# A change to a kernel

A Trainium2 kernel in raw Bass. Each change is traced through the code before it is run; then its result is given, and at the end why.

## The inputs

From the reference program:

~~~python
D_MODEL = 1024
BATCH = 1
SEQ = 256
DEPTH = 1
MEM_LEN = 256
HEAD_DIM = 64
LRU_WIDTH = D_MODEL // 2
LRU_BLOCKS = 8
LRU_BLOCK_W = LRU_WIDTH // LRU_BLOCKS
CONV_W = 4
LRU_C = 8.0
MOBA_HEADS = 4
MOBA_WIDTH = MOBA_HEADS * HEAD_DIM
MOBA_BLOCK = 256
MOBA_TOPK = 3
Q_CHUNK = 128
MEM_HEADS = 4
MEM_WIDTH = MEM_HEADS * HEAD_DIM
MIX_WIDTH = LRU_WIDTH + MOBA_WIDTH + MEM_WIDTH
IN_WIDTH = 2 * LRU_WIDTH + 3 * MOBA_WIDTH + MEM_WIDTH
D_FF = ((8 * D_MODEL // 3 + 127) // 128) * 128
NORM_EPS = 1e-6
DEPTH_2 = 2
CHUNK = 64
Q_BLOCK = 128
EPS = 1e-6
MAX_OFFSET = 4096
HG_HEADS = 4
HG_DK = 128
HG_DV = 128
HG_WIDTH = HG_HEADS * HG_DV
MLA_HEADS = 8
MLA_NOPE = 64
MLA_ROPE = 32
MLA_V = 64
MLA_Q_LORA = 384
MLA_KV_LORA = 256
MLA_DQK = MLA_NOPE + MLA_ROPE
MLA_WIDTH = MLA_HEADS * MLA_V
ROPE_BASE = 10000.0
N_EXPERTS = 16
N_GROUPS = 4
EXPERTS_PER_GROUP = N_EXPERTS // N_GROUPS
TOPK_GROUPS = 1
TOP_K = 2
D_EXPERT = 512
IN_COLS = int(sum(IN_SIZES))
_drawn_inputs = setup_inputs
def setup_inputs(seed=0):
    out = dict(first_inputs(seed))
    for name, value in second_inputs(seed + 1).items():
        if name != "x":
            out[name + "_2"] = value
    return out
def setup_inputs(seed=0):
    import zlib
    import numpy as np
    out = dict(_drawn_inputs(seed))
    spreads = {}
    factors = {'ffn1_norm': 3.167,
     'mix_norm': 4.784,
     'mem_norm': 8.0,
     'lru_a_b': 27.211,
     'lru_x_b': 21.348,
     'moba_q_norm': 6.528,
     'moba_k_norm': 4.124,
     'mem_q_norm': 5.165,
     'mem_k_norm': 8.0,
     'ffn2_norm': 3.191,
     'norm1_g_2': 4.068,
     'hg_lb_logits_2': 4.631,
     'hg_norm_g_2': 29.069,
     'q_norm_g_2': 21.704,
     'kv_norm_g_2': 19.268,
     'final_g_2': 8.724,
     'lru_conv_b': 3.359,
     'norm2_g_2': 8.0,
     'router_bias_2': 8.0}
    for name, (base, spread) in spreads.items():
        noise = np.random.default_rng([zlib.crc32(name.encode()), seed]).standard_normal(out[name].shape)
        drawn = base * np.exp(spread * noise) if base else spread * noise
        out[name] = __import__('jax').numpy.asarray(drawn.astype(out[name].dtype))
    for name, factor in factors.items():
        out[name] = (out[name] * factor).astype(out[name].dtype)
    return out
~~~

## The kernel

This version passes the check below. Parts that the changes do not touch are left out, as marked.

~~~python
from contextlib import ExitStack
import numpy as np
import concourse.bass as bass
from concourse import mybir
F32 = mybir.dt.float32
F32R = mybir.dt.float32r
I32 = mybir.dt.int32
U8 = mybir.dt.uint8
ALU = mybir.AluOpType
ACT = mybir.ActivationFunctionType
AX = mybir.AxisListType
P = 128
SEQ = 256
T = SEQ // P
D = 1024
KC = D // P
# ... lines 17 to 21 left out
DFF = 2816
LAYERS = 2
HGH, DK = 4, 128
QL, KVL, ROPE, NOPE, MV = 384, 256, 32, 64, 64
MH = 8
DQK = NOPE + ROPE
NE, NG, EPG, DE = 16, 4, 4, 512
CHUNK = 64
FB = 256
RING = 6
TILE = 2048
LEVELS = [1, 2, 4, 8, 16, 32, 64, 128]
NEG = -1.0e30
MISC = QL + KVL + ROPE
# ... lines 36 to 50 left out
def build(nc, a):
    ctx = ExitStack()
    with ctx:
# ... lines 54 to 57 left out
        bank = [ctx.enter_context(nc.psum_tensor(f"bank{i}", [P, 512], F32)) for i in range(8)]
# ... lines 59 to 68 left out
        ident = sb("ident", [P, P])
# ... lines 70 to 94 left out
        def view(at, *shape):
            n = int(np.prod(shape))
            assert at + n <= ARENA, (at, shape)
            v = arena[:, at:at + n]
            if len(shape) == 2:
                v = v.rearrange("p (a b) -> p a b", b=shape[1])
            if len(shape) == 3:
                v = v.rearrange("p (a b c) -> p a b c", b=shape[1], c=shape[2])
            if len(shape) == 4:
                v = v.rearrange("p (a b c d) -> p a b c d", b=shape[1], c=shape[2], d=shape[3])
            return v
        def rounded(name, at, *shape):
            assert at + int(np.prod(shape)) <= ARENA
            return nc.alloc_sbuf_tensor_at("sb_" + name, [P, *shape], F32R, offset=arena_at + 4 * at)
# ... lines 109 to 121 left out
        mixT = view(0, KC, SEQ)
# ... lines 123 to 134 left out
        MIX_ACC = (bank[1], bank[2], bank[3], bank[5])
# ... lines 136 to 139 left out
        lt = view(2048, LC, SEQ)
# ... lines 141 to 147 stand in the diff
        hg = view(6144, HGH, SEQ)
        hf = view(7168, HGH, SEQ)
        cum = view(8192, HGH * SEQ)
        spans = (view(9216, HGH * SEQ), view(12800, HGH * SEQ))
        hy = view(10240, HGH * SEQ)
        attT = view(11264, 3, HGH, P)
# ... lines 154 to 157 left out
        oaT = view(13312, HGH, SEQ)
# ... lines 159 to 162 left out
        vm = view(20032, T, MH, MV)
        qT96 = view(14336, MH, SEQ)
        kT96 = tuple(z[:, :, :].rearrange("p a (h c) -> p (a h) c", c=SEQ) for z in (small_a, small_b))
# ... lines 166 to 171 stand in the diff
        oa = view(8192, T, 512)
# ... lines 173 to 175 left out
        hgate = xn[:, 0, :].rearrange("p (h s) -> p h s", h=HGH)
# ... lines 177 to 179 left out
        ep = view(6144, HGH * SEQ)
        combT = view(7168, SEQ)[0:NE, :]
        xg_parts = (rounded("xg_hi", 0, KC, PICKS), rounded("xg_lo", 5120, KC, PICKS))
        moe_hi = rounded("moe_hi", 10240, 3, TILE)
# ... lines 184 to 193 left out
        before = view(24096, P)
# ... lines 195 to 203 left out
        acc = bank[0:4]
# ... lines 205 to 237 left out
        stream, place, total = [], {}, 0
# ... lines 239 to 274 left out
            tile(f"w_out{n}", rws(a["w_out"][0], n * FB, 2))
            ada_tiles(0, ADA_SPOTS[5 + spot], ADA_LATER[5 + spot])
        dense("ffn2", a["ffn2_w_in"][0], a["ffn2_w_out"][0])
        for l in range(LAYERS):
# ... lines 279 to 283 left out
            gates = lambda n: tile(f"gates{n}.{l}", cols(w2, 2048 + MISC + n * FB, FB))
# ... lines 285 to 307 left out
        tiles_used = sem("tiles_used")
# ... lines 309 to 317 left out
        SLOT_COUNTS = dict(
            act=(("xg_act", KC), ("moe_hi", 12 * NE), ("xw", 2 * NE - 2), ("m_silu", NE), ("m_hid_hi", NE), ("ye_hi", NE), ("pos_out", NE // 2)),
            pe=(("gathered", KC), ("pos_turned", 1), ("pos_bc", NE // 2), ("w_psum", NE), ("m_hidT", NE), ("scattered", NE)),
# ... lines 321 to 330 left out
        def ring_tile(buf, pos, kind):
# ... lines 332 to 343 stand in the diff
            j0 = 3 if n % 2 else 2
            return j0, (n - j0) // 2
        @block.sync
        def _(sp):
# ... lines 348 to 355 left out
            def load(pos, src, i=0):
                if not (isinstance(i, int) and pos < RING):
                    sp.wait_ge(tiles_used, RING * i + (pos - RING + 1))
# ... lines 359 to 402 left out
        def _(pool):
            done = [0]
            def link(ins):
                done[0] += 1
                ins.then_inc(s["pool_chain"], 1)
                pool.wait_ge(s["pool_chain"], done[0])
# ... lines 409 to 414 left out
            pool.affine_select(out=ident[:, :], in_=ident[:, :], compare_op=ALU.not_equal, fill=1.0,
                               base=0, pattern=[[-1, P]], channel_multiplier=1).then_inc(s["ident"], 1)
# ... lines 417 to 444 left out
            pool.iota(view(0, HGH * SEQ).bitcast(I32), [[1, HGH * SEQ]], base=0, channel_multiplier=0).then_inc(s["patterns"], 1)
# ... lines 446 to 457 left out
        def _(act):
            A = act.activation
            def used(name):
                act.wait_ge(tiles_used, place[name] + 1)
            squares = [0]
            def norm(run, event, count, split=None):
# ... lines 464 to 472 left out
                A(xn[:, 1, :], x[:, 1, :], ACT.Copy, scale=stat[:, 3, 1:2]).then_inc(s["xn"], 1)
# ... lines 474 to 483 left out
            def every_token(l):
                pos0 = place[f"moe.{l}"]
                def step(e, i=0):
                    act.wait_ge(tiles_used, RING * i + (pos0 + tile_of("g1", e) + 1))
# ... lines 488 to 514 left out
            def split(name, after=None, halves=(0, 1)):
                pos, j = place[name], split_no[name]
                act.wait_ge(ring_full[pos % RING], 16 * (pos // RING + 1))
                used(after or split_tiles[j - 2])
                for half in halves:
                    c = slice(half * TILE // 2, (half + 1) * TILE // 2)
                    A(mix_hi(name)[:, c], ring[:, pos % RING, c], ACT.Copy).then_inc(s["mix_hi"], 1)
# ... lines 522 to 527 left out
            def ffn(name, n, base):
                pos0 = place[name]
                def split(i, q):
                    act.wait_ge(ring_full[(pos0 + q) % RING], 16 * i + 16 * ((pos0 + q) // RING + 1))
                    if q >= 2:
                        act.wait_ge(tiles_used, RING * i + (pos0 + q - 1))
                    for half in range(2):
                        c = slice(half * TILE // 2, (half + 1) * TILE // 2)
                        A(w_hi[:, q % 2, c], ring[:, (pos0 + q) % RING, c], ACT.Copy).then_inc(s["w_hi"], 1)
                def silu(i, c):
                    p = c % 2
                    act.wait_ge(tiles_used, RING * i + (pos0 + ffn_pos(n, "gate", c) + 1))
# ... lines 540 to 562 left out
            def sparse(l):
                pos0 = place[f"moe.{l}"]
                def hi(q, i=0):
                    at = pos0 + q
                    act.wait_ge(ring_full[at % RING], 16 * i + 16 * (at // RING + 1))
                    if q >= 3:
                        act.wait_ge(tiles_used, RING * i + (at - 2))
# ... lines 570 to 580 left out
                def silu(e, i=0):
                    act.wait_ge(tiles_used, RING * i + (pos0 + tile_of("g1", e) + 1))
# ... lines 583 to 588 left out
                def ye_high(e, i=0):
                    act.wait_ge(tiles_used, RING * i + (pos0 + tile_of("d1", e) + 1))
                    if e:
                        act.wait_ge(s["scattered"], i + (NE * l + e))
# ... lines 593 to 601 left out
                def window(e, kh, off, i=0):
                    act.wait_ge(tiles_used, RING * i + (pos0 + tile_of("u1" if kh else "g0", e - 1) + 1))
# ... lines 604 to 667 left out
            n1 = DFF // FB
# ... lines 669 to 732 left out
            A(mixT[:, 6:8, :], PT_BANK[1][0][:, :].rearrange("p (a c) -> p a c", a=2), ACT.Copy).then_inc(s["mix_heads"], 1)
            act.wait_ge(s["lru_m2"], 1)
            A(lt[:, :, :], lt[:, :, :], ACT.Sqrt, scale=2.0).then_inc(s["lru_mult"], 1)
            used(f"ada{ADA_SLABS - 1}.0")
            A(ada_rows, bank[0][:, :], ACT.Copy).then_inc(s["ada_rows"], 1)
# ... lines 738 to 740 left out
            for l in range(LAYERS):
                run = l + 1
                tiles = layer_tiles[l]
# ... lines 744 to 777 left out
                def gate_out(n, src):
                    used(f"gates{n}.{l}")
                    A(G[:, :, n // 4, (n % 4) * FB:(n % 4 + 1) * FB],
                      src[:, :].rearrange("p (t c) -> p t c", t=T), ACT.Tanh, scale=0.5).then_inc(s["gates"], 1)
# ... lines 782 to 795 left out
                split(tiles[12])
                for n, L in enumerate(LEVELS):
# ... lines 798 to 802 left out
                    m = HGH * SEQ // (2 * L)
                    dst = hf[:, :, :].rearrange("p h s -> p (h s)").rearrange("p (m two c) -> p m two c", two=2, c=L)
                    span = spans[n % 2].rearrange("p (m two c) -> p m two c", two=2, c=L)
# ... lines 806 to 812 stand in the diff
                            ins = A(qT96[0:DQK, 4 * n + 2 * b:4 * n + 2 * b + 2, :],
                                    T_BANK[b][0:DQK, :].rearrange("p (h c) -> p h c", h=2), ACT.Copy)
                        ins.then_inc(s["mla_qk"], 1)
                    elif n < 4:
                        act.wait_ge(s["mla_turned"], 4 * l + n + 1)
                        for b in range(2):
                            ins = A(kT96[n - 2][0:DQK, 2 * b:2 * b + 2, :],
                                    T_BANK[b][0:DQK, :].rearrange("p (h c) -> p h c", h=2), ACT.Copy)
                        ins.then_inc(s["mla_qk"], 1)
                    elif n < 7:
                        act.wait_ge(s["mla_max"], 3 * l + n - 3)
                        for h in (range(MH), range(4), range(4, MH))[n - 4]:
                            p_, r = (p_first, h) if n == 4 else (p_second, MH + h)
                            ins = A(p_[:, h, :], p_[:, h, :], ACT.Exp, bias=stat[:, 4, r:r + 1],
                                    scale=DQK ** -0.5, accum_out=stat[:, 5, r:r + 1])
                        ins.then_inc(s["mla_exp"], 1)
                act.wait_ge(s["mla_pT"], 3 * l + 1)
                for b in range(2):
                    ins = A(pT_first[:, 4 * b:4 * b + 4, :], T_BANK[b][:, :].rearrange("p (h c) -> p h c", h=4), ACT.Copy)
                ins.then_inc(s["pT_act"], 1)
                if l == 0:
                    used(f"ada{ADA_SLABS - 1}.1")
                    A(ada_rows, bank[3][:, :], ACT.Copy).then_inc(s["ada_rows"], 1)
                act.wait_ge(s["mla_pT"], 3 * l + 2)
# ... lines 837 to 859 stand in the diff
                act.wait_ge(s["logits"], run)
# ... lines 861 to 865 left out
                with act.Else():
                    every_token(l)
                    if l < LAYERS - 1:
                        for name, n in SLOT_COUNTS["act"]:
                            act.sem_inc(s[name], n)
            norm(next(roots), "x", 13)
        @block.tensor
        def _(pe):
            mm, tr = pe.matmul, pe.transpose
# ... lines 875 to 891 left out
            def by_feature(name, out, x_lo, turned=None):
# ... lines 893 to 904 left out
                ins.then_inc(tiles_used, 1)
            def by_token(name, out, x_lo):
# ... lines 907 to 913 left out
                ins.then_inc(tiles_used, 1)
            def rows_parts(name, l_parts, out, start, stop, half_done=None):
                w = (ring_tile(mix_hi(name).unsqueeze(1), 0, 1024), ring_tile(w_lo, place[name], 1024))
                pe.wait_ge(s["mix_lo"], split_no[name] + 1)
                for t in range(T):
                    for kk in range(2):
                        for m, (hp, wp) in enumerate(PARTS):
                            for half in range(2):
                                ins = mm(out[2 * t + half][:, :], l_parts[hp][:, kk, t * P:(t + 1) * P],
                                         w[wp][:, kk, half * 512:(half + 1) * 512],
                                         start=start and kk == 0 and m == 0, stop=stop and kk == 1 and m == 2)
                    if half_done and t == 0:
                        ins.then_inc(s[half_done], 1)
                ins.then_inc(tiles_used, 1)
            def mem_product(name, out):
                pos = place[name]
                landed(pos)
                w = slot_view(pos, FB)
                for t in range(T):
                    for k in range(KC):
# ... lines 934 to 948 stand in the diff
                def rows(kind, e, out, kh, i=0):
                    at = pos0 + tile_of(kind, e)
# ... lines 951 to 957 left out
                    ins.then_inc(tiles_used, 1)
                def down(e, i=0, first=False, last=False):
# ... lines 960 to 979 left out
            def ffn(name, n, base, turned):
                pos0 = place[name]
# ... lines 982 to 986 left out
                def first(i, c, early=False):
# ... lines 988 to 990 left out
                    for b, kind in enumerate(("gate", "up")):
# ... lines 992 to 1002 left out
                        ins.then_inc(tiles_used, 1)
# ... lines 1004 to 1016 stand in the diff
                for c in range(1, j0):
# ... lines 1018 to 1024 left out
            def sparse(l):
                pos0 = place[f"moe.{l}"]
# ... lines 1027 to 1040 left out
                def rows(kind, e, out, kh, i=0):
# ... lines 1042 to 1049 left out
                    ins.then_inc(tiles_used, 1)
# ... lines 1051 to 1058 left out
                def down(e, i=0):
# ... lines 1060 to 1062 left out
                    for kh, kind in enumerate(("d0", "d1")):
                        w = parts(kind, e, 1024, i)
                        for kk in range(2):
                            for m, (hp, wp) in enumerate(PARTS):
                                for half in range(2):
                                    ins = mm(bank[6 + half][:, :], h[hp][:, 2 * kh + kk, :], w[wp][:, kk, half * 512:(half + 1) * 512],
                                             start=kh == 0 and kk == 0 and m == 0, stop=kh == 1 and kk == 1 and m == 2)
                        ins.then_inc(tiles_used, 1)
                def scatter(e, i=0, first=False, last=False):
# ... lines 1072 to 1082 stand in the diff
                    for j in range(4):
                        ins = tr(bank[4][:, j * P:(j + 1) * P], hid[:, j * P:(j + 1) * P], ident[:, :])
# ... lines 1085 to 1124 left out
                with pe.Fori(0, NE - 2) as i:
                    expert(2, i)
                    scatter(1, i)
                    turn_hidden(2, i)
                down(NE - 1)
                scatter(NE - 1, last=True)
            def ada(l, m, out):
                pos = place[f"ada{m}.{l}"]
                landed(pos)
                w = slot_view(pos, FB)
# ... lines 1135 to 1139 left out
                ins.then_inc(tiles_used, 1)
            def ada_turn(l, out):
                pe.wait_ge(s["ada_rows"], l + 1)
                pe.wait_ge(s["small_in"], 1)
                for q in range(4):
                    ins = mm(out[:, 12 * q:12 * q + 12], ada_rows[:, q * P:(q + 1) * P], group_sum[:, :], start=True, stop=True)
# ... lines 1146 to 1151 left out
            pe.wait_ge(s["ident"], 1)
# ... lines 1153 to 1160 left out
            n1 = DFF // FB
            ffn("ffn1", n1, 0, 0)
            pe.wait_ge(s["product"], n1)
# ... lines 1164 to 1258 left out
            pe.wait_ge(s["mix_heads"], 1)
# ... lines 1260 to 1266 stand in the diff
            pe.wait_ge(s["mod"], 1)
            ffn("ffn2", n1, n1, 2)
            pe.wait_ge(s["x"], 6)
            for l in range(LAYERS):
# ... lines 1271 to 1295 left out
                for n in range(2):
# ... lines 1297 to 1303 left out
                    ins.then_inc(tiles_used, 1)
                pe.wait_ge(s["gates"], 8 * l + 1)
# ... lines 1306 to 1322 left out
                def second_pT(half, out):
                    for n in range(8):
                        ins = tr(out[n // 4][:, (n % 4) * P:(n % 4 + 1) * P],
                                 p_second[:, 4 * half + n // 2, (n % 2) * P:(n % 2 + 1) * P], ident[:, :])
                    ins.then_inc(s["mla_pT"], 1)
                def mla(n):
# ... lines 1329 to 1344 left out
                    else:
                        pe.wait_ge(s["mla_max"], 3 * l + 3)
                        pe.wait_ge(s["mla_p"], 3 * l + 1)
# ... lines 1348 to 1350 left out
                for n in range(8):
                    if n >= 3:
                        pe.wait_ge(s["gates"], 8 * l + n - 2)
# ... lines 1354 to 1362 left out
                    else:
                        pe.wait_ge(s["hy"], 8 * l + n)
                        pe.wait_ge(s["level_added"], 9 * l + n)
                        left = right = hy[:, :].rearrange("p (h s) -> p h s", h=HGH)
                    for t in range(T):
                        for h in range(HGH):
                            ins = mm(bank[4 + t][:, h * P:(h + 1) * P], left[:, h, t * P:(t + 1) * P],
# ... lines 1370 to 1384 stand in the diff
                    mm(bank[4][:, h * P:(h + 1) * P], attT[:, 0, h, :], vh_[:, 0, h, :], start=True, stop=True)
                for h in range(HGH):
                    mm(bank[5][:, h * P:(h + 1) * P], attT[:, 1, h, :], vh_[:, 1, h, :], start=True, stop=False)
                    ins = mm(bank[5][:, h * P:(h + 1) * P], attT[:, 2, h, :], vh_[:, 0, h, :], start=False, stop=True)
# ... lines 1389 to 1397 stand in the diff
                for h in range(MH):
                    o, at = (h % 2) * MV, (h // 2 % 2) * SEQ
                    out = bank[h // 4][o:o + MV, at:at + SEQ]
                    mm(out[:, 0:P], vm[:, 0, h, :], pT_first[:, h, :], start=True, stop=True)
# ... lines 1402 to 1420 stand in the diff
                        ins = tr(bank[4 + k // 2][:, (k % 2) * SEQ + t * P:(k % 2) * SEQ + (t + 1) * P],
                                 merged[:, t, k * P:(k + 1) * P], ident[:, :])
                        if t and k % 2:
                            ins.then_inc(s["mergedT"], 1)
                for n in range(4):
                    pe.wait_ge(s["mT_dve"], 4 * l + n + 1)
                    rows_parts(f"w_out{n}.{l}", [z[:, 2 * n:2 * n + 2, :] for z in mT_parts], acc, n == 0, n == 3,
                               "acc_half" if n == 3 else None)
# ... lines 1429 to 1455 left out
                with pe.Else():
                    for t in range(T):
                        ins = tr(bank[2][0:NE, t * P:(t + 1) * P], rt[:, 15, t * NE:(t + 1) * NE], ident[:, :])
# ... lines 1459 to 1463 left out
                    ins.then_inc(s[f"full_pe.{l}"], 1)
                    pe.wait_ge(s[f"full_act.{l}"], 1)
# ... lines 1466 to 1471 stand in the diff
        def _(v):
            done = [0]
            def link(ins):
                done[0] += 1
                ins.then_inc(s["dve_chain"], 1)
                v.wait_ge(s["dve_chain"], done[0])
            ts, tt, stt, cp = v.tensor_scalar, v.tensor_tensor, v.scalar_tensor_tensor, v.tensor_copy
            M, AD = ALU.mult, ALU.add
            def used(name):
                v.wait_ge(tiles_used, place[name] + 1)
# ... lines 1482 to 1524 left out
            def every_token(l):
                pos0 = place[f"moe.{l}"]
                def step(e, i=0):
                    v.wait_ge(s[f"full_act.{l}"], i + (e + 2))
                    v.wait_ge(tiles_used, RING * i + (pos0 + tile_of("u1", e) + 1))
# ... lines 1530 to 1539 left out
                v.wait_ge(tiles_used, pos0 + 6 * NE)
# ... lines 1541 to 1558 left out
            def split(name):
                pos, j = place[name], split_no[name]
                for half in range(2):
                    v.wait_ge(s["mix_hi"], 2 * j + half + 1)
                    c = slice(half * TILE // 2, (half + 1) * TILE // 2)
                    ins = tt(w_lo[:, pos % RING, c], ring[:, pos % RING, c], mix_hi(name)[:, c].bitcast(F32), ALU.subtract)
                ins.then_inc(s["mix_lo"], 1)
# ... lines 1566 to 1572 left out
            def ffn(name, n, base, between=()):
                pos0 = place[name]
                def split(i, q):
                    for half in range(2):
                        v.wait_ge(s["w_hi"], 2 * RING * i + (2 * (3 * base + q) + half + 1))
                        c = slice(half * TILE // 2, (half + 1) * TILE // 2)
                        slot = (pos0 + q) % RING
                        ins = tt(w_lo[:, slot, c], ring[:, slot, c], w_hi[:, q % 2, c].bitcast(F32), ALU.subtract)
                    ins.then_inc(s["w_lo"], 1)
                def product(i, c):
                    p = c % 2
                    v.wait_ge(s["silu"], 2 * i + (base + c + 1))
                    v.wait_ge(tiles_used, RING * i + (pos0 + ffn_pos(n, "up", c) + 1))
# ... lines 1586 to 1605 left out
                    step(i, j0 + 1)
# ... lines 1607 to 1613 stand in the diff
                    slot = (pos0 + q) % RING
                    for half in range(2):
                        v.wait_ge(s["moe_hi"], 2 * RING * i + (12 * NE * l + 2 * q + half + 1))
                        c = slice(half * TILE // 2, (half + 1) * TILE // 2)
# ... lines 1618 to 1628 left out
                def product(e, i=0):
                    v.wait_ge(s["w_slot"], i + (NE * l + e + 1))
                    v.wait_ge(s["m_silu"], i + (NE * l + e + 1))
                    v.wait_ge(tiles_used, RING * i + (pos0 + tile_of("u1", e) + 1))
# ... lines 1633 to 1636 left out
                def puts(e, i=0):
                    if e:
                        v.wait_ge(s["scattered"], i + (NE * l + e))
# ... lines 1640 to 1670 left out
                cp(sel_r[0:NE, :, :], ident[0:NE, 0:NE].unsqueeze(2).broadcast_to([NE, NE, P])).then_inc(s["posT"], 1)
# ... lines 1672 to 1679 left out
                with v.Fori(0, NE - 2) as i:
# ... lines 1681 to 1699 stand in the diff
                    link(ins)
                    tt(x[:, t, :], x[:, t, :], xn[:, t, :], AD).then_inc(s["x"], 1)
            def modulation(l):
# ... lines 1703 to 1706 left out
                stt(scol[:, l, 0, :], modc[:, l, 8:16], 1.0, col("n1", 8 * l, 8), AD, M)
                stt(scol[:, l, 1, :], modc[:, l, 32:40], 1.0, col("n2", 8 * l, 8), AD, M).then_inc(s["mod"], 1)
                v.wait_ge(s["mod"], l + 1)
# ... lines 1710 to 1741 left out
            def level_masks():
                v.wait_ge(s["patterns"], 2)
                v.wait_ge(s["ident"], 1)
# ... lines 1745 to 1766 left out
            cp(abcol[:, :, :].rearrange("p a b -> p (a b)"), bank[1][:, 0:LAYERS * 48]).then_inc(s["pcol"], 1)
            v.wait_ge(s["pcol"], 1)
            ffn_begin("ffn1", 0)
# ... lines 1770 to 1776 stand in the diff
            cp(qk4[:, 3, :], bank[1][:, :]).then_inc(s["qk_in"], 1)
# ... lines 1778 to 1780 left out
            link(tt(group_sum[:, :], ident[:, 0:12], ident[:, 32:44], AD))
            link(tt(group_sum[:, :], group_sum[:, :], ident[:, 64:76], AD))
            tt(group_sum[:, :], group_sum[:, :], ident[:, 96:108], AD).then_inc(s["small_in"], 1)
# ... lines 1784 to 1889 left out
            link(tt(li[:, :, :], li[:, :, :], lt[:, :, :], M))
# ... lines 1891 to 1905 stand in the diff
                run = l + 1
                normalise_x()
                tiles = layer_tiles[l]
                split(tiles[0])
                turn_parts_biased(3 + l, lambda k: scol[:, l, 0, k:k + 1], lambda k: modc[:, l, k:k + 1])
                split(tiles[1])
                for n in range(2, 9):
                    split(tiles[n])
                v.wait_ge(s["h_act"], 3 * l + 3)
                for h in range(HGH):
# ... lines 1916 to 2014 left out
                for n, L in enumerate(LEVELS):
# ... lines 2016 to 2025 left out
                    y = by(hy[:, :])
# ... lines 2027 to 2033 stand in the diff
                            scores, r0 = p_first, 0
                            for b in range(2):
                                ins = tt(p_first[:, 4 * b:4 * b + 4, :], T_BANK[b][:, :].rearrange("p (h c) -> p h c", h=4),
                                         mla_mask[:, 0:1, 0:P].broadcast_to([P, 4, P]), AD)
                        else:
                            h0 = 4 * (n - 5)
                            scores, r0 = p_second[:, h0:h0 + 4, :], MH + h0
                            for b in range(2):
                                ins = tt(p_second[:, h0 + 2 * b:h0 + 2 * b + 2, :],
                                         T_BANK[b][:, :].rearrange("p (h c) -> p h c", h=2),
# ... lines 2044 to 2046 left out
                    if n >= 5:
# ... lines 2048 to 2051 left out
                        for h in range(width):
                            ins = ts(p_[:, h0 + h, :], p_[:, h0 + h, :], stat[:, 6, r0 + h:r0 + h + 1], None, M)
# ... lines 2054 to 2067 stand in the diff
                link(v.tensor_reduce(stat[:, 0, 0:8], sq.rearrange("p (r c) -> p r c", c=P), AX.X, AD))
                inverse_root(8, DK)
# ... lines 2070 to 2074 left out
                for n in range(2):
# ... lines 2076 to 2081 stand in the diff
                    ins = stt(oaT[:, h, :], bank[2 + h // 2][:, (h % 2) * SEQ:(h % 2 + 1) * SEQ], col("hgn", 4 * l + h),
                              hgate[:, h, :], M, M)
# ... lines 2084 to 2090 stand in the diff
                for t in range(T):
                    for half_ in range(2):
# ... lines 2093 to 2102 stand in the diff
                    link(ins)
                    tt(merged[:, t, :], merged[:, t, :], xn[:, t, :], AD).then_inc(s["merged"], 1)
                for k in range(KC):
                    if k % 2 == 0:
                        v.wait_ge(s["mT_act"], 4 * l + k // 2 + 1)
                    ins = tt(mT_parts[1][:, k, :], bank[4 + k // 2][:, (k % 2) * SEQ:(k % 2 + 1) * SEQ],
# ... lines 2109 to 2120 stand in the diff
                turn(6 + 2 * l, hT, lambda k: scol[:, l, 1, k:k + 1], lambda k: modc[:, l, 24 + k:25 + k])
# ... lines 2122 to 2185 left out
                with v.Else():
# ... lines 2187 to 2197 left out
                    v.sem_inc(s["dve_chain"], KC // 2)
# ... lines 2199 to 2205 stand in the diff
            v.wait_ge(s["final_in"], 16)
            tt(xn[:, :, :], xn[:, :, :], fin.unsqueeze(1).broadcast_to([P, T, D]), M).then_inc(s["out_ready"], 1)
_INS = ["x", "mem", "ffn1_norm", "ffn1_w_in", "ffn1_w_out", "mix_norm", "mem_norm", "w_in", "lru_conv_w", "lru_conv_b",
        "lru_a_w", "lru_a_b", "lru_x_w", "lru_x_b", "lru_lambda", "moba_q_norm", "moba_k_norm", "mem_w_kv",
        "mem_q_norm", "mem_k_norm", "w_out", "ffn2_norm", "ffn2_w_in", "ffn2_w_out", "c_2", "positions_2", "ada_w_2",
# ... lines 2211 to 2225 left out
~~~

## The check

Each version is built for the chip and then run in the instruction-level simulator with its race detector on. The run must end, and the outputs must be finite and agree with the reference within bounds. A version can fail by a data race, a semaphore race, a deadlock, NaN or inf, wrong values, a read of memory that it has not written, or a refusal by the build. The simulator fills memory that was never written with NaN and refuses most reads of bytes that still belong to an earlier tile.

## Change 1, to the kernel above

~~~diff
--- before.py
+++ after.py
@@ -141,7 +141,7 @@
         lt2 = view(3072, LC, SEQ)
         gel = view(5120, LC, SEQ)
         lru_w_all = view(24576, 2, LC, P)
-        ada_rows = view(15360, 512)
+        ada_rows = view(16384, 512)
         G = view(0, T, 2, D)
         hq = view(4096, HGH, SEQ)
         hk = view(5120, HGH, SEQ)
@@ -166,6 +166,7 @@
         ymT_parts = (over("ymT_hi", small_b_at, 4, SEQ), rounded("ymT_lo", 25152, 4, SEQ))
         oaT_parts = (rounded("oaT_hi", 16960, HGH, SEQ), rounded("oaT_lo", 17984, HGH, SEQ))
         mT_parts = (hT_hi, hT_lo_l)
+        tail_hi = rounded("tail_hi", 4096, 2, TILE)
         T_BANK, P_BANK = bank[6:8], (bank[0], bank[2])
         merged = view(16960, T, D)
         diag = view(19008, KC, P)
@@ -332,12 +333,14 @@
             w = buf[:, pos % buf.shape[1], :]
             return w.rearrange("p (k n) -> p k n", n=kind)
         w_in_tiles = [f"w_in{n}" for n in range(8)]
+        TAIL = ("br_b0", "br_b1", "w_out0", "w_out1", "br_a0", "br_a1", "w_out2", "w_out3")
         layer_tiles = [[f"proj{n}.{l}" for n in (0, 1, 6, 7, 2, 3, 4, 5)] + [f"misc{n}.{l}" for n in range(3)]
-                       + [f"gates{n}.{l}" for n in range(8)] + [f"br_b{n}.{l}" for n in range(2)]
-                       + [f"br_a{n}.{l}" for n in range(2)] + [f"w_out{n}.{l}" for n in range(4)] for l in range(LAYERS)]
+                       + [f"gates{n}.{l}" for n in range(8)] + [f"{name}.{l}" for name in TAIL] for l in range(LAYERS)]
         split_tiles = w_in_tiles + layer_tiles[0] + layer_tiles[1]
         split_no = {name: j for j, name in enumerate(split_tiles)}
         def mix_hi(name):
+            if name[:6] in ("w_out0", "w_out1") and "." in name:
+                return tail_hi[:, int(name[5]), :]
             buf = proj_hi if "." in name else w_hi
             return buf[:, split_no[name] % 2, :]
         def loop_shape(n):
@@ -806,7 +809,10 @@
                     after = cum.rearrange("p (m two c) -> p m two c", two=2, c=L) if L == CHUNK else span
                     A(dst[:, :, 1, :], after[:, :, 1, :], ACT.Exp)
                     A(dst[:, :, 0, :], span[:, :, 0, :], ACT.Exp, scale=-1.0).then_inc(s["decay"], 1)
-                    split(tiles[13 + n])
+                    if n < 6:
+                        split(tiles[13 + n])
+                    elif n == 7:
+                        split(f"br_b0.{l}", after=f"gates6.{l}")
                     if n < 2:
                         act.wait_ge(s["mla_turned"], 4 * l + n + 1)
                         for b in range(2):
@@ -837,23 +843,26 @@
                 for b in range(2):
                     ins = A(pT_second[:, 2 * b:2 * b + 2], P_BANK[b][:, :].rearrange("p (h a c) -> p h a c", h=2, a=T), ACT.Copy)
                 ins.then_inc(s["pT_act"], 1)
+                split(f"br_b1.{l}", after=f"gates7.{l}")
                 root(next(roots))
                 act.wait_ge(s["mla_pv"], run)
                 for n in range(2):
                     ins = A(ymT_parts[0][:, 2 * n:2 * n + 2, :], two[n], ACT.Copy)
                 ins.then_inc(s["ymT"], 1)
+                act.wait_ge(s["hg_o"], run)
+                for n in range(2):
+                    split(f"w_out{n}.{l}", after=f"gates7.{l}")
                 act.wait_ge(s["oaT_out"], run)
                 A(oaT_parts[0][:, :, :], oaT[:, :, :], ACT.Copy).then_inc(s["oaT_hi"], 1)
-                for n in range(21, 25):
-                    split(tiles[n])
+                for name, after in (("br_a0", "br_b0"), ("br_a1", "br_b1"), ("w_out2", "br_a0")):
+                    split(f"{name}.{l}", after=f"{after}.{l}")
                 for k in range(KC):
                     if k % 2 == 0:
                         act.wait_ge(s["mergedT"], 4 * l + k // 2 + 1)
                     ins = A(mT_parts[0][:, k, :], bank[4 + k // 2][:, (k % 2) * SEQ:(k % 2 + 1) * SEQ], ACT.Copy)
                     if k % 2:
                         ins.then_inc(s["mT_act"], 1)
-                split(tiles[25])
-                split(tiles[26])
+                split(f"w_out3.{l}", after=f"br_a1.{l}")
                 norm(next(roots), "x", 7 + 4 * l)
                 turn(6 + 2 * l, hT, lambda k: scol[:, l, 1, k:k + 1], lambda k: modc[:, l, 24 + k:25 + k])
                 A(xn_parts[0][:, :, :], xn[:, :, :], ACT.Copy).then_inc(s["xn_hi"], 1)
@@ -934,15 +943,17 @@
                         ins = mm(out[:, t * FB:(t + 1) * FB], memT[:, k, t * P:(t + 1) * P], w[:, k, :],
                                  start=k == 0, stop=k == KC - 1)
                 ins.then_inc(tiles_used, 1)
-            def rows_product(pos, lhs, out, start, stop, i=0):
+            def rows_product(pos, lhs, out, start, stop, i=0, half_done=None):
                 landed(pos, i)
                 w = slot_view(pos, 1024)
-                for kk in range(2):
-                    for t in range(T):
+                for t in range(T):
+                    for kk in range(2):
                         for half in range(2):
                             ins = mm(out[2 * t + half][:, :], lhs[:, kk, t * P:(t + 1) * P],
                                      w[:, kk, half * 512:(half + 1) * 512],
                                      start=start and kk == 0, stop=stop and kk == 1)
+                    if half_done and t == 0:
+                        ins.then_inc(s[half_done], 1)
                 ins.then_inc(tiles_used, 1)
             def every_token(l):
                 pos0 = place[f"moe.{l}"]
@@ -1004,13 +1015,15 @@
                 def second(i, c, start=False, stop=False):
                     pe.wait_ge(s["hidden"], 2 * i + (base + c + 1))
                     w = parts(i, 3 * n - 1 if stop else 3 * c + 4, 1024)
-                    for kk in range(2):
-                        for t in range(T):
+                    for t in range(T):
+                        for kk in range(2):
                             for m, (hp, wp) in enumerate(PARTS):
                                 h = hid_parts[hp][:, c % 2, kk * SEQ + t * P:kk * SEQ + (t + 1) * P]
                                 for half in range(2):
                                     ins = mm(acc[2 * t + half][:, :], h, w[wp][:, kk, half * 512:(half + 1) * 512],
                                              start=start and kk == 0 and m == 0, stop=stop and kk == 1 and m == 2)
+                        if stop and t == 0:
+                            ins.then_inc(s["acc_half"], 1)
                     ins.then_inc(tiles_used, 1)
                 first(0, 0, early=True)
                 j0, turns = loop_shape(n)
@@ -1072,11 +1085,13 @@
                     pe.wait_ge(s["put"], i + (NE * l + e + 1))
                     pe.wait_ge(s["ye_hi"], i + (NE * l + e + 1))
                     pe.wait_ge(s["ye_lo"], i + (NE * l + e + 1))
-                    for hl in range(2):
-                        for t in range(T):
+                    for t in range(T):
+                        for hl in range(2):
                             for half in range(2):
                                 ins = mm(acc[2 * t + half][:, :], put[:, t * P:(t + 1) * P], ye_parts[:, hl, half * 512:(half + 1) * 512],
                                          start=first and hl == 0, stop=last and hl == 1)
+                        if last and t == 0:
+                            ins.then_inc(s["acc_half"], 1)
                     ins.then_inc(s["scattered"], 1)
                 def turn_hidden(e, i=0):
                     pe.wait_ge(s["m_prod"], i + (NE * l + e + 1))
@@ -1260,7 +1275,7 @@
             for spot, n in enumerate((2, 3, 0, 1)):
                 if n == 0:
                     pe.wait_ge(s["mix_lru"], 1)
-                rows_product(place[f"w_out{n}"], mixT[:, 2 * n:2 * n + 2, :], MIX_ACC, n == 2, n == 1)
+                rows_product(place[f"w_out{n}"], mixT[:, 2 * n:2 * n + 2, :], MIX_ACC, n == 2, n == 1, half_done="acc_half" if n == 1 else None)
                 ada_spot(5 + spot)
             ada_turn(0, bank[0])
             turn(4)
@@ -1370,15 +1385,18 @@
                                      right[:, h, t * P:(t + 1) * P], start=True, stop=True)
                     ins.then_inc(s["level"], 1)
                     mla(n)
+                pe.wait_ge(s["gates"], 8 * l + 7)
+                pe.wait_ge(s["mla_p"], 3 * l + 2)
+                second_pT(0, P_BANK)
                 pe.wait_ge(s["hy"], 8 * l + 8)
                 pe.wait_ge(s["level_added"], 9 * l + 8)
                 y = hy[:, :].rearrange("p (h s) -> p h s", h=HGH)
                 for h in range(HGH):
                     ins = mm(bank[4][:, h * P:(h + 1) * P], y[:, h, 0:P], y[:, h, P:SEQ], start=True, stop=True)
                 ins.then_inc(s["level"], 1)
-                pe.wait_ge(s["gates"], 8 * l + 7)
-                pe.wait_ge(s["mla_p"], 3 * l + 2)
-                second_pT(0, P_BANK)
+                pe.wait_ge(s["pT_act"], 2 * l + 1)
+                pe.wait_ge(s["mla_p"], 3 * l + 3)
+                second_pT(1, T_BANK)
                 pe.wait_ge(s["level_added"], 9 * l + 9)
                 vh_ = vh[:, :, :].rearrange("p t (h c) -> p t h c", h=HGH)
                 for h in range(HGH):
@@ -1389,9 +1407,6 @@
                 ins.then_inc(s["hg_o"], 1)
                 if l == 0:
                     ada_turn(1, bank[3])
-                pe.wait_ge(s["pT_act"], 2 * l + 1)
-                pe.wait_ge(s["mla_p"], 3 * l + 3)
-                second_pT(1, T_BANK)
                 pe.wait_ge(s["gates"], 8 * l + 8)
                 pe.wait_ge(s["pT_act"], 2 * l + 2)
                 pe.wait_ge(s["pT_dve"], run)
@@ -1402,19 +1417,21 @@
                     for kb in range(T):
                         ins = mm(out[:, P:SEQ], vm[:, kb, h, :], pT_second[:, h, kb, :], start=kb == 0, stop=kb == T - 1)
                 ins.then_inc(s["mla_pv"], 1)
-                pe.wait_ge(s["mod"], 2)
                 pe.wait_ge(s["oa_rows"], run)
-                for h in range(HGH):
-                    for t in range(T):
-                        ins = tr(bank[2 + h // 2][:, (h % 2) * SEQ + t * P:(h % 2) * SEQ + (t + 1) * P],
-                                 oa[:, t, h * P:(h + 1) * P], ident[:, :])
-                ins.then_inc(s["oaT"], 1)
                 pe.wait_ge(s["ymT_lo"], run)
                 for n in range(2):
                     rows_parts(f"br_b{n}.{l}", [z[:, 2 * n:2 * n + 2, :] for z in ymT_parts], bank[4:8], n == 0, n == 1)
+                    if n == 0:
+                        pe.wait_ge(s["mod"], 2)
+                        for h in range(HGH):
+                            for t in range(T):
+                                ins = tr(bank[2 + h // 2][:, (h % 2) * SEQ + t * P:(h % 2) * SEQ + (t + 1) * P],
+                                         oa[:, t, h * P:(h + 1) * P], ident[:, :])
+                        ins.then_inc(s["oaT"], 1)
                 pe.wait_ge(s["oaT_lo"], run)
                 for n in range(2):
-                    rows_parts(f"br_a{n}.{l}", [z[:, 2 * n:2 * n + 2, :] for z in oaT_parts], acc, n == 0, n == 1)
+                    rows_parts(f"br_a{n}.{l}", [z[:, 2 * n:2 * n + 2, :] for z in oaT_parts], acc, n == 0, n == 1,
+                               "br_half" if n else None)
                 for t in range(T):
                     pe.wait_ge(s["merged"], T * l + t + 1)
                     for k in range(KC):
@@ -1466,6 +1483,7 @@
                     pe.wait_ge(s[f"full_dve.{l}"], 2)
                     every_token(l)
                     if l < LAYERS - 1:
+                        pe.sem_inc(s["acc_half"], 1)
                         for name, n in SLOT_COUNTS["pe"]:
                             pe.sem_inc(s[name], n)
         @block.vector
@@ -1607,7 +1625,6 @@
                 product(0, n - 1)
                 hidden(0, n - 1)
                 split(0, 3 * n - 1)
-                v.wait_ge(tiles_used, pos0 + 3 * n)
             def sparse(l):
                 pos0 = place[f"moe.{l}"]
                 def lo(q, i=0):
@@ -1681,19 +1698,27 @@
                     period(2, 10, i)
                 puts(NE - 1)
                 ye_low(NE - 1)
-                v.wait_ge(s["scattered"], NE * (l + 1))
-            def add_to_x(scale, out=acc):
-                for t in range(T):
+                add_gated_to_x(lambda: v.wait_ge(s["scattered"], NE * (l + 1)))
+            halves = [0]
+            def add_to_x(scale, whole_done, out=acc):
+                halves[0] += 1
+                for t in range(T):
+                    if t:
+                        whole_done()
+                    else:
+                        v.wait_ge(s["acc_half"], halves[0])
                     for half in range(2):
                         xs = x[:, t, half * 512:(half + 1) * 512]
                         ins = stt(xs, out[2 * t + half][:, :], scale, xs, M, AD)
                     ins.then_inc(s["x"], 1)
-            def add_gated_to_x(l=None):
-                for t in range(T):
-                    if l is not None and t == 0:
-                        v.wait_ge(s["acc_half"], l + 1)
-                    elif l is not None:
-                        used(f"w_out3.{l}")
+            def add_gated_to_x(whole_done=None):
+                if whole_done:
+                    halves[0] += 1
+                for t in range(T):
+                    if whole_done and t:
+                        whole_done()
+                    elif whole_done:
+                        v.wait_ge(s["acc_half"], halves[0])
                     for half in range(2):
                         ins = tt(xn[:, t, half * 512:(half + 1) * 512], acc[2 * t + half][:, :],
                                  gbc[:, half * 512:(half + 1) * 512], M)
@@ -1770,7 +1795,7 @@
             turn_parts(1, 0, gain("ffn1"))
             n1 = DFF // FB
             ffn("ffn1", n1, 0)
-            add_to_x(0.5)
+            add_to_x(0.5, lambda: v.wait_ge(tiles_used, place["ffn1"] + 3 * n1))
             v.wait_ge(s["x"], 2)
             normalise_x()
             used("mem_kv0")
@@ -1891,15 +1916,14 @@
             link(v.tensor_tensor_scan(lt_flat, lt2[:, :, :].rearrange("p c s -> p (c s)"),
                                       li[:, :, :].rearrange("p c s -> p (c s)"), 0.0, M, AD))
             tt(mixT[:, 0:4, :], lt[:, :, :], gel[:, :, :], M).then_inc(s["mix_lru"], 1)
-            used("w_out1")
-            add_to_x(1.0, MIX_ACC)
+            add_to_x(1.0, lambda: used("w_out1"), MIX_ACC)
             v.wait_ge(s["x"], 4)
             normalise_x()
             modulation(0)
             ffn_begin("ffn2", n1)
             turn_parts(4, 2, gain("ffn2"))
             ffn("ffn2", n1, n1, (rope_angles, level_masks))
-            add_to_x(0.5)
+            add_to_x(0.5, lambda: v.wait_ge(tiles_used, place["ffn2"] + 3 * n1))
             v.wait_ge(s["x"], 6)
             scale = DK ** -0.5
             for l in range(LAYERS):
@@ -2027,7 +2051,8 @@
                     tt(y[:, :, 1, :], dec[:, :, 1, :], by(hq[:, :, :].rearrange("p h s -> p (h s)"))[:, :, 1, :], M)
                     tt(y[:, :, 0, :], dec[:, :, 0, :], by(hk[:, :, :].rearrange("p h s -> p (h s)"))[:, :, 0, :], M)\
                         .then_inc(s["hy"], 1)
-                    split(tiles[13 + n])
+                    if n < 6:
+                        split(tiles[13 + n])
                     if 4 <= n < 7:
                         v.wait_ge(s["mla_s"], 3 * l + n - 3)
                         if n == 4:
@@ -2054,14 +2079,15 @@
                         ins.then_inc(s["mla_p"], 1)
                 v.wait_ge(s["level"], 9 * l + 9)
                 cp(attT[:, 2], bank[4][:, :].rearrange("p (h c) -> p h c", h=HGH)).then_inc(s["level_added"], 1)
-                v.wait_ge(s["hg_o"], run)
-                for t in range(T):
-                    ins = ts(oa[:, t, :], bank[4 + t][:, :], scale, None, M)
-                link(ins)
                 v.wait_ge(s["mla_pT"], 3 * l + 3)
                 for b in range(2):
                     ins = cp(pT_second[:, 4 + 2 * b:6 + 2 * b], T_BANK[b][:, :].rearrange("p (h a c) -> p h a c", h=2, a=T))
                 ins.then_inc(s["pT_dve"], 1)
+                split(f"br_b0.{l}")
+                v.wait_ge(s["hg_o"], run)
+                for t in range(T):
+                    ins = ts(oa[:, t, :], bank[4 + t][:, :], scale, None, M)
+                link(ins)
                 sq = oa_sq[:, :]
                 oa_flat = oa[:, :, :].rearrange("p t c -> p (t c)")
                 link(tt(sq, oa_flat, oa_flat, M))
@@ -2076,6 +2102,7 @@
                     ins = tt(ymT_parts[1][:, 2 * n:2 * n + 2, :], two[n], ymT_parts[0][:, 2 * n:2 * n + 2, :].bitcast(F32),
                              ALU.subtract)
                 ins.then_inc(s["ymT_lo"], 1)
+                split(f"br_b1.{l}")
                 v.wait_ge(s["h_act"], 3 * l + 2)
                 v.wait_ge(s["oaT"], run)
                 for h in range(HGH):
@@ -2084,7 +2111,9 @@
                 ins.then_inc(s["oaT_out"], 1)
                 v.wait_ge(s["oaT_hi"], run)
                 tt(oaT_parts[1][:, :, :], oaT[:, :, :], oaT_parts[0][:, :, :].bitcast(F32), ALU.subtract).then_inc(s["oaT_lo"], 1)
-                split(tiles[21])
+                split(f"w_out0.{l}")
+                split(f"w_out1.{l}")
+                split(f"br_a0.{l}")
                 gate_diag(l, 16)
                 v.wait_ge(s["oaT_out"], run)
                 used(f"br_b1.{l}")
@@ -2093,10 +2122,12 @@
                         c = slice(half_ * 512, half_ * 512 + 512)
                         ins = stt(xn[:, t, c], G[:, t, 1, c], 1.0, bank[4 + 2 * t + half_][:, :], AD, M)
                 link(ins)
-                split(tiles[22])
-                split(tiles[23])
-                used(f"br_a1.{l}")
-                for t in range(T):
+                split(f"br_a1.{l}")
+                for t in range(T):
+                    if t == 0:
+                        v.wait_ge(s["br_half"], run)
+                    else:
+                        used(f"br_a1.{l}")
                     for half_ in range(2):
                         c = slice(half_ * 512, half_ * 512 + 512)
                         ins = stt(merged[:, t, c], G[:, t, 0, c], 1.0, acc[2 * t + half_][:, :], AD, M)
@@ -2109,12 +2140,11 @@
                              mT_parts[0][:, k, :].bitcast(F32), ALU.subtract)
                     if k % 2:
                         ins.then_inc(s["mT_dve"], 1)
-                split(tiles[24])
+                split(f"w_out2.{l}")
                 gate_copy(2 * l + 1, 0.5)
-                split(tiles[25])
-                split(tiles[26])
+                split(f"w_out3.{l}")
                 v.wait_ge(s["gbc"], 2 * l + 1)
-                add_gated_to_x(l)
+                add_gated_to_x(lambda: used(f"w_out3.{l}"))
                 v.wait_ge(s["x"], 8 + 4 * l)
                 normalise_x()
                 gate_diag(l, 40)
@@ -2199,7 +2229,7 @@
                     if l < LAYERS - 1:
                         for name, n in SLOT_COUNTS["v"]:
                             v.sem_inc(s[name], n)
-                add_gated_to_x()
+                    add_gated_to_x()
                 v.wait_ge(s["x"], 10 + 4 * l)
             normalise_x()
             v.wait_ge(s["xn"], 18)
~~~

### Trace

1. Hunks in order, contents only.
 - `ada_rows` moves from columns 15360–15872 to 16384–16896.
 - New `tail_hi` covers 4096–8192. `TAIL` reorders `layer_tiles`, and `mix_hi` sends w_out0 and w_out1 of the layers to `tail_hi`.
 - ACT: splits for n≥6 are replaced by named splits. A `hg_o` wait is added before the w_out0/1 splits.
 - PE: `rows_product`, `second` and `scatter` put t outermost and increment `acc_half`. `second_pT` calls move up. The oaT transposes move between br_b0 and br_b1. br_a1 increments `br_half`, and the dense branch gets `sem_inc(acc_half, 1)`.
 - DVE: `ffn`'s final wait moves into `add_to_x`. `add_gated_to_x` moves into `sparse` and into `Else`. The splits and the pT copy are reordered.

2. Tile numbering. Eight proj, three misc and eight gates tiles give indices 0–18. TAIL is br_b0 19, br_b1 20, w_out0 21, w_out1 22, br_a0 23, br_a1 24, w_out2 25, w_out3 26. ACT issues 12, then 13–18 at n=0..5, br_b0 at n=7, br_b1, w_out0, w_out1, br_a0, br_a1, w_out2, w_out3. DVE follows the same order, so the `mix_hi` wait of `2 * j + half + 1` names the right tile each time.

3. Are the two `proj_hi` slots free when overwritten? br_b0 shares parity with gates6, br_b1 with gates7, br_a0 with br_b0, br_a1 with br_b1, w_out2 with br_a0 and w_out3 with br_a1. Each `after=` names exactly that tile. Layer 1's tile 0 has j=35, and j−2=33 is w_out2.0, so the default also fits.

4. Can the early w_out1 load starve the ring? With gates7 at p and PE order br_b0, br_b1, br_a0, br_a1, w_out0, w_out1, the last is p+6 in layer 1 (p+9 in layer 0, where three ada tiles follow gates7). In layer 1 it needs `tiles_used` ≥ p+1, which is gates7 done, and `after=f"gates7.{l}"` asks the same; in layer 0 it needs p+4, the three ada tiles done too, which PE runs before br_b0. The stream lines are left out, but PE's order of these tiles is unchanged.

5. Does `tail_hi` hit live data? It covers hq, hk, hg and hf. ACT has passed `mla_pv` and `hg_o`; `hg_o` follows `level_added` 9l+9, which DVE posts after its last reads of those views. The place of `oa_sq` is left out. Readers of `tail_hi` are the DVE splits and PE's w_out0/1, which wait on `mix_lo`.

6. PE reorder. `second_pT(0)` needs gates 8l+7 and `mla_p` 3l+2, which DVE gives at n=6. `second_pT(1)` needs `pT_act` 2l+1 and `mla_p` 3l+3, given at n=7 before DVE's `level` 9l+9 wait. DVE then waits `mla_pT` 3l+3, now issued before `hg_o`. No cycle appears. Banks 6 and 7 are rewritten by br_b0 only after `pT_dve`; banks 4 and 5 only after `oa_rows`.

7. oaT transposes into banks 2 and 3 still wait on `mod` 2, and br_a waits on `oaT_lo`, downstream of DVE's bank reads. The `br_half` wait equals run, matching one increment per layer. The line creating semaphores is left out.

8. `acc_half` counts: ffn1 1, w_out1 2, ffn2 3, w_out3.0 4, sparse 0 5, w_out3.1 6, sparse 1 7. DVE's `halves` advances in exactly that order, because the `Else` call has no argument. PE's `Else` adds one for layer 0. Banks of t=0 are finished when the increment fires: the Trainium skill on TensorE states that matmuls complete in program order.

9. `add_gated_to_x` holds more than that wait. Per t it runs `link(ins)`, and `link` does `done[0] += 1`, increments `dve_chain` and waits for `done[0]`. That counter is Python state, advanced while the program is built, whichever branch runs on the chip. Formerly the call stood after the `If`/`Else`, so its two links were built once and ran once. Now it is built inside `sparse` and again inside `Else`, so four links are built and only two run.

10. Is that compensated? In the printed `Else`, `v.sem_inc(s["dve_chain"], KC // 2)` adds 4, which reads as standing for four links of the sparse branch. The diff leaves it at 4 and adds no increment at the end of the sparse branch. Call the count before the branches B, with four other sparse links and none in the dense branch.
 - Sparse taken: the links reach B+6 on the chip. The build then counts two more in `Else`, so `done[0]` is B+8.
 - The next link on the common path raises the semaphore to B+7 and waits for B+9.
 - Dense taken: `sem_inc` gives B+4; the first link in `add_gated_to_x` raises it to B+5 and waits for B+7. It stops there.

11. Could the passing version have a reset of `done[0]` at the head of `Else`? Lines 2187–2197 are left out. No printed line saves or restores the counter, and the literal `KC // 2` looks like a hand count for a counter that is not restored. A reset plus a later bump would make both branches agree; the printed text does not show one.

12. Is a link certain to follow? After layer 0, layer 1 runs `link(ins)` after the `oa` scaling and `link(v.tensor_reduce(...))`. These wait for a value two higher than any increment gives, and nothing else printed feeds `dve_chain`. DVE would stall, with PE and ACT behind it.

13. Remaining places. `ada_rows` leaves qT96's range; who else uses 16384–16896 is left out. `ffn`'s removed `tiles_used` wait returns in the `whole_done` lambdas with the same count, and MIX_ACC keeps `used("w_out1")`.

14. Weighing. The reordering, slots, banks and half counts close on printed lines. The one open fault is `dve_chain` counted twice across exclusive branches, certain on every schedule unless an unprinted reset exists. The forecast is that the vector engine will wait for ever at a chain link after the first expert layer.

Verdict before the run: it deadlocks (chance of passing: 40 in 100).

### Result

The version failed with a data race.

~~~text
RaceCondition: Single-core race (core 0)
WRITE(sb_arena) without proper synchronization with prior op READ(sb_oaT_hi_59) which is PE instruction #4862, but this WRITE is only synchronized with PE instructions through #4858.
Prior Instruction I-6089 :  PE Matmult out=[dt.float32@bank3_set:[[512, 128], [1, 512]]] in=[dt.float32r@sb_w_lo_50_set+6656:[[12288, 128], [1, 512]], dt.float32r@sb_oaT_hi_59_set+640:[[1024, 128], [1, 128]]] start_tensor_calc=False stop_tensor_calc=False tile_size=(128, 128) tile_position=(0, 0) 
Current Instruction I-10331 : DVE TensorScalarPtr out=[dt.float32@sb_arena_set+17472:[[27200, 128], [1, 512]]] in=[dt.float32@sb_arena_set+512:[[27200, 128], [1, 512]], 1, dt.float32@bank1_set:[[512, 128], [1, 512]]] op0=AluOpType.add reverse0=False op1=AluOpType.mult reverse1=False apply_transpose=False is_tensor_scalar_addr=False is_scalar_tensor_tensor=True is_tensor_tensor_scan=False negate_second_output=False  update:S[dve_chain]++1
~~~

## Trying a fix

DVE writes `sb_arena` at 17472 while PE #4862 may still read `sb_oaT_hi` at +640; DVE has synchronized only through #4858. `merged` starts at 16960, as `oaT_hi` does, so the write is `merged[:, 0, 512:1024]`, over heads 2 and 3. The read, into bank 3, is head 2 at t=1 in `br_a1`. The change's `br_half` fires after t=0: it frees banks 0 and 1, not those heads. Heads 0 and 1 belong to `br_a0`, so the first half may start early; the second needs `used(f"br_a1.{l}")`. Waiting there keeps that start, and moving `merged` would rest on left-out lines. Steps 9 and 10 name a separate printed risk: T sparse links are also counted in `Else`. Subtracting T restores the old build count.

~~~diff
--- before.py
+++ after.py
@@ -1700,4 +1700,5 @@
                 ye_low(NE - 1)
                 add_gated_to_x(lambda: v.wait_ge(s["scattered"], NE * (l + 1)))
+                done[0] -= T
             halves = [0]
             def add_to_x(scale, whole_done, out=acc):
@@ -2127,7 +2128,7 @@
                     if t == 0:
                         v.wait_ge(s["br_half"], run)
-                    else:
-                        used(f"br_a1.{l}")
                     for half_ in range(2):
+                        if half_:
+                            used(f"br_a1.{l}")
                         c = slice(half_ * 512, half_ * 512 + 512)
                         ins = stt(merged[:, t, c], G[:, t, 0, c], 1.0, acc[2 * t + half_][:, :], AD, M)
~~~

The second half of `merged` t=0 and both halves of t=1 now follow all `br_a1` reads, and PE needs nothing from DVE to finish that tile. The subtraction leaves `Else` the count it had in the passing version; its two links then match the two run by the sparse branch. The remaining risk is an overlap in left-out places, such as early `xn` writes during the last scatter. A pass is the likelier outcome. Chance of passing: 77 in 100.

The patched version passed the check.

The run confirms that no read of br_a1 races with `merged` and that both hunks together pass; the patched version was not run on a chip. The race is cured, and the start of t=0's second half during the t=1 matmuls is given up. Moving `oaT_parts` over `hy` and `attT` might mend it too, but that rests on left-out lines. Neither the need for `done[0] -= T` nor its effect was tested alone. "PE needs nothing from DVE" is false: `rows_parts` waits on `mix_lo`, which DVE's earlier split gives.

## Why change 1 failed

The rule, from the message: a write must be synchronized with earlier reads of its bytes, and finished accumulators do not end the reads of an operand that the other half still uses. Before the change, the `used(f"br_a1.{l}")` that stood ahead of both t rows protected these lines, since `rows_parts` raises `tiles_used` only after its last matmul. A chip can be harmed: per the Trainium skill engines run in parallel, ordered only by semaphores, so t=1 could read overwritten operands.

The trace in hindsight. Step 7 fell short at a sentence that is true as far as it goes: "The `br_half` wait equals run, matching one increment per layer." It counted the semaphore and the bank reads, but never asked what else the replaced wait guarded. `merged = view(16960, T, D)` stands four lines after the `oaT_parts` line in the changed code, with the same 16960, and the t=1 matmuls still read `l_parts[hp][:, kk, t * P:(t + 1) * P]`. Step 14's claim that the reordering closes on printed lines is therefore false, and so is its claim that `dve_chain` is the one open fault.

Steps 9 to 12 name a second fault, the doubled links on `dve_chain`. The first run stopped at the race, and the patched version also restores the count, so no run shows whether that deadlock would have come. It turns on how the left-out lines of `Else` treat `done[0]`. The subtraction gives those lines the count that they had in the passing version.

To carry over. When a wait for a whole product is split so that a consumer starts after half of it, check not only that its inputs are finished but also whether the bytes it writes overlap operands that the other half still reads.
